# A change to a kernel

A Trainium2 kernel in raw Bass. Each change is traced through the code before it is run; then its result is given, and at the end why.

## The inputs

From the reference program:

~~~python
D_MODEL = 1024
BATCH = 1
SEQ = 1024
DEPTH = 1
HEAD_DIM = 64
NSA_HEADS = 8
NSA_KV = 2
SWA_HEADS = 8
SWA_KV = 2
SWA_WINDOW = 128
NSA_CMP_LEN = 32
NSA_CMP_STRIDE = 16
NSA_CMP_HIDDEN = 4 * HEAD_DIM
NSA_SEL_LEN = 64
NSA_TOP_N = 16
NSA_WINDOW = 512
BLOCK_Q = 128
SEL_Q_BLOCK = 64
D_FF = 4 * D_MODEL
LN_EPS = 1e-5
NEG_INF = -1e30
FORCE_SCORE = 1e9
NSA_Q = NSA_HEADS * HEAD_DIM
NSA_KVW = NSA_KV * HEAD_DIM
SWA_Q = SWA_HEADS * HEAD_DIM
SWA_KVW = SWA_KV * HEAD_DIM
IN_SIZES = (NSA_Q, NSA_KVW, NSA_KVW, NSA_KVW, NSA_KVW, NSA_KVW, NSA_KVW, 3 * NSA_HEADS, SWA_Q, SWA_KVW, SWA_KVW, D_MODEL, D_MODEL)
IN_COLS = sum(IN_SIZES)
kernel_name = "nsa_swa_sink_hybrid_deepnorm"
_drawn_inputs = setup_inputs
def setup_inputs(seed: int = 0) -> dict:
    key = jax.random.key(seed)
    ks = jax.random.split(key, 18)
    beta = (8.0 * DEPTH) ** -0.25
    def nrm(k, shape, scale):
        return jax.random.normal(k, shape, jnp.float32) * scale
    return {
        "x": nrm(ks[0], (BATCH, SEQ, D_MODEL), 1.0),
        "w_in": nrm(ks[1], (DEPTH, D_MODEL, IN_COLS), D_MODEL ** -0.5),
        "cmp_pos_k": nrm(ks[2], (DEPTH, NSA_CMP_LEN, HEAD_DIM), 0.02),
        "cmp_w1_k": nrm(ks[3], (DEPTH, NSA_CMP_LEN, HEAD_DIM, NSA_CMP_HIDDEN), (NSA_CMP_LEN * HEAD_DIM) ** -0.5),
        "cmp_w2_k": nrm(ks[4], (DEPTH, NSA_CMP_HIDDEN, HEAD_DIM), NSA_CMP_HIDDEN ** -0.5),
        "cmp_pos_v": nrm(ks[5], (DEPTH, NSA_CMP_LEN, HEAD_DIM), 0.02),
        "cmp_w1_v": nrm(ks[6], (DEPTH, NSA_CMP_LEN, HEAD_DIM, NSA_CMP_HIDDEN), (NSA_CMP_LEN * HEAD_DIM) ** -0.5),
        "cmp_w2_v": nrm(ks[7], (DEPTH, NSA_CMP_HIDDEN, HEAD_DIM), NSA_CMP_HIDDEN ** -0.5),
        "sink_logits": nrm(ks[8], (DEPTH, SWA_HEADS), 0.5),
        "w_branch_a": nrm(ks[9], (DEPTH, NSA_Q, D_MODEL), beta * NSA_Q ** -0.5),
        "w_branch_b": nrm(ks[10], (DEPTH, SWA_Q, D_MODEL), beta * SWA_Q ** -0.5),
        "w_out": nrm(ks[11], (DEPTH, D_MODEL, D_MODEL), beta * D_MODEL ** -0.5),
        "ln1_g": 1.0 + nrm(ks[12], (DEPTH, D_MODEL), 0.02),
        "ln1_b": nrm(ks[13], (DEPTH, D_MODEL), 0.02),
        "w_up": nrm(ks[14], (DEPTH, D_MODEL, D_FF), D_MODEL ** -0.5),
        "w_down": nrm(ks[15], (DEPTH, D_FF, D_MODEL), beta * D_FF ** -0.5),
        "ln2_g": 1.0 + nrm(ks[16], (DEPTH, D_MODEL), 0.02),
        "ln2_b": nrm(ks[17], (DEPTH, D_MODEL), 0.02),
    }
def setup_inputs(seed=0):
    import zlib
    import numpy as np
    out = dict(_drawn_inputs(seed))
    spreads = {}
    factors = {'cmp_pos_k': 8.0,
     'cmp_w1_k': 8.0,
     'cmp_w2_k': 7.933,
     'cmp_pos_v': 8.0,
     'cmp_w1_v': 3.642,
     'sink_logits': 8.0,
     'ln1_g': 2.774,
     'ln2_g': 8.172,
     'ln2_b': 8.219,
     'ln1_b': 6.667}
    for name, (base, spread) in spreads.items():
        noise = np.random.default_rng([zlib.crc32(name.encode()), seed]).standard_normal(out[name].shape)
        drawn = base * np.exp(spread * noise) if base else spread * noise
        out[name] = __import__('jax').numpy.asarray(drawn.astype(out[name].dtype))
    for name, factor in factors.items():
        out[name] = (out[name] * factor).astype(out[name].dtype)
    return out
~~~

## The kernel

This version passes the check below. Parts that the changes do not touch are left out, as marked.

~~~python
from contextlib import ExitStack
import numpy as np
import concourse.bass as bass
from concourse import mybir
F32 = mybir.dt.float32
F32R = mybir.dt.float32r
ALU = mybir.AluOpType
ACT = mybir.ActivationFunctionType
P = 128
SEQ = 1024
D_MODEL = 1024
HEAD_DIM = 64
HEADS = 8
KV = 2
R = HEADS // KV
CMP_LEN = 32
CMP_STRIDE = 16
CMP_HIDDEN = 4 * HEAD_DIM
SWA_WINDOW = 128
NSA_WINDOW = 512
D_FF = 4 * D_MODEL
LN_EPS = 1e-5
MASKED = 2.0 ** 100
ALPHA = 2.0 ** 0.25
QB = SEQ // P
KT = D_MODEL // P
HALF = 512
CB = 64
CT = CMP_LEN * HEAD_DIM // P
BRANCHES = 3
CHUNK = 2
CHUNKS = D_FF // (CHUNK * P)
KVW = KV * HEAD_DIM
COL_QA = 0
COL_KC = HEADS * HEAD_DIM
COL_VC = COL_KC + KVW
COL_KS = COL_VC + KVW
COL_VS = COL_KS + KVW
COL_KW = COL_VS + KVW
COL_VW = COL_KW + KVW
COL_GA = COL_VW + KVW
COL_QB = COL_GA + BRANCHES * HEADS
COL_KB = COL_QB + HEADS * HEAD_DIM
COL_VB = COL_KB + KVW
COL_GATE_A = COL_VB + KVW
COL_GATE_B = COL_GATE_A + D_MODEL
SLOPES = [2.0 ** (-8.0 * (i + 1) / (2 * HEADS)) for i in range(2 * HEADS)]
GATES = 2 * D_MODEL // P
TURNS = {"swa": 1, "nsa": 3}
PT_RING = 4
HANDOVER = 0.15
GELU_IN = (2.0 / np.pi) ** 0.5
def mixer(u):
    return "swa" if u["kind"] == "swa" else "nsa"
def at_least(engine, sem, count):
    if not (isinstance(count, int) and count <= 0):
        engine.wait_ge(sem, count)
def attention_units():
    units, step, part, seg, block = [], 0, 0, 0, 0
# ... lines 60 to 95 left out
def attention_orders(units, mixer, q_free, score_free, block_free):
    def cost(kind, u, i):
        if kind in ("scores", "maxima", "exp", "scale"):
            keys = [s["keys"] for s in u["parts"][i]]
            return {"scores": sum(2 * max(0.11, n / 2400) for n in keys), "maxima": sum(0.07 + n / 960 for n in keys),
                    "exp": sum(0.31 + n / 1200 for n in keys), "scale": sum(0.25 + n / 1200 for n in keys)}[kind]
        return {"stage_high": 0.85, "stage_low": 0.85, "sinks": 0.1, "sums": 0.08, "turn": 0.43, "high": 0.5,
                "low": 0.62, "weigh": 0.43, "out_low": 0.5, "out": 0.7, "split_high": 1.0, "split_low": 1.15,
                "branch_high": 1.0, "branch_low": 1.15,
                "gate_piece": 1.3, "gate_out": 1.1}[kind]
    engines = {"pe": ("weigh", "turn", "scores", "gate_piece"),
               "act": ("split_high", "gate_out", "out_low", "high", "exp", "stage_high"),
               "dve": ("split_low", "out", "low", "sums", "stage_low", "maxima"),
               "pool": ("scale", "sinks")}
    if mixer == "nsa":
        engines = {"pe": ("weigh", "turn", "scores"),
                   "act": ("out_low", "high", "exp", "stage_high", "branch_high"),
                   "dve": ("out", "low", "sums", "stage_low", "maxima", "branch_low"), "pool": ("scale",)}
    steps = [u for u in units if u["first_of_step"]]
    parts = [(u, i) for u in units for i in range(len(u["parts"]))]
    blocks = [(u, i) for u in units for i in range(len(u["blocks"]))]
    swa = [u for u in units if u["kind"] == "swa"]
    ends_of_step = [u for u in units if u["last_of_step"]]
    work = {"stage_high": [(u, 0) for u in steps], "stage_low": [(u, 0) for u in steps],
            "out_low": [(u, 0) for u in ends_of_step], "out": [(u, 0) for u in ends_of_step], "sinks": [(u, 0) for u in swa],
            **{k: parts for k in ("scores", "maxima", "exp", "sums", "scale")},
            **{k: blocks for k in ("turn", "high", "low", "weigh")}, "gate_piece": [(None, n) for n in range(GATES * KT)],
# ... lines 123 to 130 left out
        work.update(branch_high=[(None, 0)], branch_low=[(None, 0)])
        ends.update(branch_high=[], branch_low=[])
# ... lines 133 to 148 left out
    orders = {engine: [] for engine in engines}
    while any(len(ends[kind]) < len(work[kind]) for kind in work):
        ready = []
        for engine, kinds in engines.items():
# ... lines 153 to 160 left out
        start, _, engine, kind, n = min(ready)
# ... lines 162 to 166 left out
def layer(nc, x, w_in, pos_k, w1_k, w2_k, pos_v, w1_v, w2_v, sinks, w_branch_a, w_branch_b, w_out,
# ... lines 168 to 171 left out
    def sb(name, at, shape, dt=F32):
        return nc.alloc_sbuf_tensor_at(name, shape, dt, offset=base + int(at * kb_))
    def sem(name):
        return ctx.enter_context(nc.semaphore(name))
    ident = sb("ident", 0, [P, P])
# ... lines 177 to 191 left out
    w_hi = [sb(f"w_hi{i}", 42 + 4 * i, [P, KT, P], F32R) for i in range(2)]
    w_lo = [sb(f"w_lo{i}", 50 + 4 * i, [P, KT, P], F32R) for i in range(2)]
    xh = sb("xh", 58, [P, KT, SEQ], F32R)
    xl = sb("xl", 90, [P, KT, SEQ], F32R)
# ... lines 196 to 213 left out
    hh = sb("hh", 58, [P, KT, SEQ], F32R)
    hl = sb("hl", 90, [P, KT, SEQ], F32R)
# ... lines 216 to 231 left out
    acc = sb("acc", 122, [P, QB, D_MODEL])
# ... lines 233 to 253 left out
    gates_dram = nc.dram_tensor("gates", [2, KT, P, SEQ], F32, kind="Internal").ap()
# ... lines 255 to 257 left out
    ps = ctx.enter_context(nc.psum_tensor("ps", [P, 8, HALF], F32))
    def wide(bank):
        return ps[:, bank:bank + 2, :].rearrange("p a b -> p (a b)")
    def score_row(part):
        first, banks = score_bank[part]
        return ps[:, first:first + banks, :].rearrange("p a b -> p (a b)")
    def tiles(bank):
        return ps[:, bank:bank + 2, :].rearrange("p a (b c) -> p (a b) c", c=P)
    SCORE_BANKS = {"swa": (4, 5), "nsa": (0, 1, 2, 3)}
    TURN_BANKS = {"swa": (6,), "nsa": (4, 5, 6)}
    OUT_BANK = 7
    HIDDEN_BANK, SMALL_BANK = 6, 7
    Y_BANK = ((0, 2), (4, 6))
    const_ready = sem("const_ready")
    window_masks_ready = sem("window_masks_ready")
    masks_ready = sem("masks_ready")
    pool_step = sem("pool_step")
    small_in = sem("small_in")
    sinks_in = sem("sinks_in")
    cmp_w_in = sem("cmp_w_in")
    x_in = [sem(f"x_in{i}") for i in range(2)]
    x_turned = [sem(f"x_turned{i}") for i in range(2)]
    xh_ready = [sem(f"xh_ready{i}") for i in range(2)]
    xl_ready = [sem(f"xl_ready{i}") for i in range(2)]
    w_loaded = [sem(f"w_loaded{i}") for i in range(2)]
    w_hi_ready = [sem(f"w_hi_ready{i}") for i in range(2)]
    w_lo_ready = [sem(f"w_lo_ready{i}") for i in range(2)]
    product_done = [sem(f"product_done{i}") for i in range(2)]
# ... lines 286 to 348 left out
    z_ready = [sem(f"z_ready{i}") for i in range(2)]
# ... lines 350 to 365 left out
    h_turned = sem("h_turned")
    hh_ready = sem("hh_ready")
    hl_ready = sem("hl_ready")
# ... lines 369 to 380 left out
        before = last_unit_of.get(u["buffer"])
# ... lines 382 to 397 left out
    orders = {m: attention_orders(units, m, q_free, [parts for parts, _ in scores_free],
                                  [u["buffer_free"] for u in units]) for m in SCORE_BANKS}
    SWA_STEPS = sum(u["kind"] == "swa" for u in units)
    SWA_BLOCKS = sum(len(u["blocks"]) for u in units if u["kind"] == "swa")
    SWA_SEGS = sum(len(u["segs"]) for u in units if u["kind"] == "swa")
    def probs(u):
        return {"swa": p_swa[u["step"] % 2], "slc": p_slc, "wc": p_wc}[u["kind"]]
    def slope(u, s):
        return float(SLOPES[(0 if u["kind"] == "swa" else HEADS) + R * u["g"] + s["r"]])
    def turn_bank(u, t):
        return TURN_BANKS[mixer(u)][t % TURNS[mixer(u)]]
    def query_scale(u, r):
        return float(np.float32(-HEAD_DIM ** -0.5 / slope(u, {"r": r})))
    def table(u, s):
        if s["what"] == "cmp":
            return t_cmp[:, u["qb"], :]
        t = {"slc": t_slc, "win": t_win, "swa": t_swa}[s["what"]]
        return t[:, s["table0"]:s["table0"] + s["keys"]]
    def heads_out(u):
        return qb_ if u["kind"] == "swa" else qa
    W_COLS = ([COL_KB, COL_VB] + [COL_QB + j * P for j in range(4)]
              + [col + j * P for j in range(KT) for col in (COL_GATE_A, COL_GATE_B)]
              + [COL_KC, COL_VC] + [COL_QA + j * P for j in range(4)] + [COL_KS, COL_VS, COL_KW, COL_VW, COL_GA])
    GATE_USE = 3
    NSA_USE = GATE_USE + KT
    UP_USE = ((len(W_COLS) + 1) // 2, len(W_COLS) // 2)
    def wait_taken(engine, slot, uses):
        if GATE_USE < uses <= NSA_USE:
            engine.wait_ge(gate_copied[slot], uses - GATE_USE)
        elif uses > 0:
            engine.wait_ge(product_taken[slot], uses if uses <= GATE_USE else uses - KT)
    SHIFTED_BY_POOL = QB - 2
    def columns(w, col):
        return w[0, :, bass.ds(col, P)].rearrange("(k p) c -> p k c", p=P)
# ... lines 432 to 434 left out
        def load_x(n, slot, tile, loaded, used):
            at_least(sp, used[slot], n)
            sp.dma_start(x_raw[slot][:, :], x[0, bass.ds(tile * P, P), :]).then_inc(loaded[slot], 16)
        def load_w(slot, n, src):
            at_least(sp, w_lo_ready[slot], n)
            sp.dma_start(w_raw[slot][:, :, :], src).then_inc(w_loaded[slot], 16)
        def load_row(slot, n, src):
            at_least(sp, row_lo_ready[slot], n)
            sp.dma_start(row_raw[slot][:, :], src).then_inc(row_loaded[slot], 16)
# ... lines 444 to 447 left out
        def load_block(b):
            load_w(b % 2, b // 2, columns(w_in, W_COLS[b]))
# ... lines 450 to 457 left out
        def store_gates(j):
            for side in range(2):
                sp.wait_ge(gate_copied[side], j + 1)
                sp.dma_start(gates_dram[side, j, :, :], gate_raw[side][:, :]).then_inc(gate_stored[side], 16)
# ... lines 462 to 480 left out
        def load_branches(j):
            slot = j % 2
            for side, w in enumerate((w_branch_a, w_branch_b)):
                sp.dma_start(w_raw[slot][:, 4 * side:4 * side + 4, :], columns(w, j * P)).then_inc(wb_loaded[slot], 16)
        def load_gates(j):
            for side in range(2):
                sp.dma_start(sg[j % 2][:, side, :], gates_dram[side, j, :, :]).then_inc(gates_back[j % 2], 16)
# ... lines 488 to 503 left out
        for slot in range(2):
# ... lines 505 to 515 left out
        for slot in range(CHUNK):
            load_row(slot, 0, w_down[0, slot * P:(slot + 1) * P, :])
        for slot in range(CHUNK):
# ... lines 519 to 527 left out
        for slot in range(CHUNK):
# ... lines 529 to 537 left out
    def _(pool):
# ... lines 539 to 559 left out
        def place_sinks(u):
            at_least(pool, probs_turned, u["buffer_free"])
            keys = u["parts"][0][0]["keys"]
            pool.tensor_copy(probs(u)[:, :, keys], sink_neg[:, R * u["g"]:R * (u["g"] + 1)]).then_inc(sinks_placed, 1)
        def scale_probs(u, part):
            pool.wait_ge(scale_ready, u["part0"] + part + 1)
            for s in u["parts"][part]:
                row = probs(u)[:, s["r"], s["at"]:s["at"] + s["keys"]]
                gate_col = BRANCHES * (R * u["g"] + s["r"]) + {"cmp": 0, "slc": 1, "win": 2, "swa": 0}[s["what"]]
                pool.tensor_scalar(row, row, row_s[mixer(u)][:, u["number"] % 2, s["column"]:s["column"] + 1],
                                   1.0 if u["kind"] == "swa" else gate[:, u["qb"], gate_col:gate_col + 1],
                                   ALU.mult, ALU.mult).then_inc(probs_ready, 1)
# ... lines 572 to 610 left out
        def norm_affine(t):
            pool.wait_ge(normed, t + 1)
            pool.tensor_tensor(acc[:, t, :], acc[:, t, :], ln_g[:, :], ALU.mult).then_inc(ln_scaled, 1)
            pool.wait_ge(ln_scaled, t + 1)
            pool.tensor_tensor(acc[:, t, :], acc[:, t, :], ln_b[:, :], ALU.add).then_inc(ln_done, 1)
        pool.wait_ge(ln_in, 32)
        for t in range(QB):
            norm_affine(t)
        for t in range(QB):
            pool.wait_ge(h_turned, t + 1)
            pool.tensor_scalar(acc[:, t, :], acc[:, t, :], ALPHA, 1.0, ALU.mult, ALU.mult).then_inc(residual_ready, 1)
        with pool.Fori(0, CHUNKS) as c:
            for slot in range(CHUNK):
# ... lines 624 to 627 left out
        for t in range(SHIFTED_BY_POOL):
            pool.wait_ge(scaled2, t + 1)
            pool.tensor_tensor(acc[:, t, :], acc[:, t, :], ln_b[:, :], ALU.add).then_inc(out_ready, 1)
    @block.scalar
    def _(act):
        def split_x(n, slot, tile):
            act.wait_ge(x_turned[slot], n + 1)
            act.activation(xh[:, :, bass.ds(tile * P, P)], tiles(4 + 2 * slot), ACT.Copy).then_inc(xh_ready[slot], 1)
        def split_w(slot, n):
            act.wait_ge(w_loaded[slot], (n + 1) * 16)
            at_least(act, product_done[slot], n)
            act.activation(w_hi[slot][:, :, :], w_raw[slot][:, :, :], ACT.Copy).then_inc(w_hi_ready[slot], 1)
        split_x(0, 0, 0)
        split_x(0, 1, 1)
        with act.Fori(1, QB // 2) as i:
            for slot in range(2):
                split_x(i, slot, i * 2 + slot)
        def keys_high(what, slot, n):
            act.wait_ge(product_done[slot], n + 1)
            for g in range(KV):
                rows = slice(g * HEAD_DIM, (g + 1) * HEAD_DIM)
                for to in range(2):
                    act.activation(k_hi[what][to * HEAD_DIM:(to + 1) * HEAD_DIM, g, :], wide(2 * slot)[rows, :],
                                   ACT.Copy).then_inc(kv_hi_ready, 1)
        def values_high(what, i):
            act.wait_ge(v_turned, i + 1)
            for g in range(KV):
                act.activation(v_hl[what][:, :, g, 0:HEAD_DIM], tiles(4)[:, :, g * HEAD_DIM:(g + 1) * HEAD_DIM],
                               ACT.Copy).then_inc(v_hi_ready, 1)
        def product_out(dst, slot, n):
            act.wait_ge(product_done[slot], n + 1)
            act.activation(dst, wide(2 * slot), ACT.Copy).then_inc(product_taken[slot], 1)
        split_w(0, 0)
        split_w(1, 0)
        split_w(0, 1)
        keys_high("swa", 0, 0)
        split_w(1, 1)
        product_out(vT[:, :], 1, 0)
        for i in range(2):
            product_out(qb_[:, 2 * i, :], 0, i + 1)
            split_w(0, i + 2)
            if i == 0:
                values_high("swa", 0)
            split_w(1, i + 2)
        def stage_queries(u):
            step = u["step"]
            at_least(act, scores_done, q_free[step])
            for r in range(R):
                rows = slice((r % 2) * HEAD_DIM, (r % 2 + 1) * HEAD_DIM)
                act.activation(q_st[mixer(u)][step % 2][rows, r, :],
                               heads_out(u)[rows, 2 * u["g"] + r // 2, u["qb"] * P:(u["qb"] + 1) * P],
                               ACT.Copy, scale=query_scale(u, r)).then_inc(q_hi_ready, 1)
        def exps(u, part):
            p, m = probs(u), mixer(u)
            for s in u["parts"][part]:
                n = u["number"] % 2
                c = s["column"]
                act.wait_ge(row_max, s["number"] + 1)
                if u["kind"] == "swa":
                    act.wait_ge(sinks_placed, u["step"] + 1)
                row = p[:, s["r"], s["at"]:s["at"] + s["keys"] + (u["kind"] == "swa")]
                act.activation(row, row, ACT.Exp, scale=-1.0, bias=m_neg[m][:, n, c:c + 1],
                               accum_out=row_l[m][:, n, c:c + 1]).then_inc(exp_done, 1)
        def turned_high(u, i):
            t, m = u["block0"] + i, mixer(u)
            rows = CB if u["blocks"][i][0] == "cmp" else P
            act.wait_ge(probs_turned, t + 1)
            at_least(act, values_done, t - PT_RING + 1)
            act.activation(pt_hi[m][t % PT_RING][0:rows, :, :],
                           ps[0:rows, turn_bank(u, t), :].rearrange("p (r q) -> p r q", r=R),
                           ACT.Copy).then_inc(pt_hi_ready, 1)
        def outputs_low(u):
            act.wait_ge(values_done, u["block0"] + len(u["blocks"]))
            at_least(act, o_ready, 2 * u["step"])
            act.activation(o_sum[mixer(u)][0:HEAD_DIM, :, :],
                           ps[HEAD_DIM:P, OUT_BANK, :].rearrange("p (r q) -> p r q", r=R),
                           ACT.Copy).then_inc(o_low_ready, 1)
        def branch_high(slot, i):
            act.wait_ge(wb_loaded[slot], i * 32 + 32)
            at_least(act, y_done[0], i * 2 + (slot - 1) if not isinstance(i, int) or i else 0)
            act.activation(w_hi[slot][:, :, :], w_raw[slot][:, :, :], ACT.Copy).then_inc(wb_hi_ready[slot], 1)
        def gate_out(b):
            side, j = b % 2, b // 2
            act.wait_ge(product_done[side], GATE_USE + j + 1)
            at_least(act, gate_stored[side], 16 * j)
            act.activation(gate_raw[side][:, :], wide(2 * side), ACT.Copy).then_inc(gate_copied[side], 1)
# ... lines 714 to 771 left out
        def merge(i, more):
            for slot in range(2):
                act.wait_ge(gates_back[slot], i * 32 + 32)
                act.activation(sg[slot][:, :, :], sg[slot][:, :, :], ACT.Sigmoid).then_inc(sg_ready[slot], 1)
                act.wait_ge(wo_loaded, i * 32 + 16 * (slot + 1))
                act.activation(wo_hi[:, i * 2 + slot, :], wo_raw[:, :], ACT.Copy).then_inc(wo_hi_ready, 1)
                if more:
                    branch_high(slot, i + 1)
        act.wait_ge(o_ready, 2 * STEPS)
        act.wait_ge(values_done, BLOCKS)
        for half in range(2):
            act.activation(oah[:, 2 * half:2 * half + 2, :], qa[:, 2 * half:2 * half + 2, :],
                           ACT.Copy).then_inc(oa_hi_ready, 1)
        merge(0, True)
        with act.Fori(1, KT // 2 - 1) as i:
            merge(i, True)
        merge(KT // 2 - 1, False)
        def stage_merged(slot, n, tile):
            at_least(act, mix_done[slot], n)
            act.activation(mst_hi[slot][:, :, :], merged[:, :, bass.ds(tile * P, P)],
                           ACT.Copy).then_inc(mst_hi_ready[slot], 1)
        def deviation(slot, count):
            act.wait_ge(var_ready, count + 1)
            act.activation(rstd[:, slot, 0:1], mv[:, slot, 1:2], ACT.Sqrt, bias=eps[:, :]).then_inc(std_ready, 1)
        act.wait_ge(y_done[1], KT)
        act.wait_ge(merged_ready, KT - 1)
        for slot in range(2):
            act.activation(mst_hi[slot][:, 0:KT - 1, :], merged[:, 0:KT - 1, slot * P:(slot + 1) * P],
                           ACT.Copy).then_inc(mst_head_hi, 1)
        act.wait_ge(merged_ready, KT)
        for slot in range(2):
            act.activation(mst_hi[slot][:, KT - 1, :], merged[:, KT - 1, slot * P:(slot + 1) * P],
                           ACT.Copy).then_inc(mst_hi_ready[slot], 1)
        act.wait_ge(y_done[0], KT)
        split_w(0, UP_USE[0])
        with act.Fori(0, QB // 2 - 1) as i:
            for slot in range(2):
                deviation(slot, i * 2 + slot)
                stage_merged(slot, i + 1, (i + 1) * 2 + slot)
        for slot in range(2):
            deviation(slot, QB - 2 + slot)
        split_w(1, UP_USE[1])
        act.wait_ge(mix_done[1], QB // 2)
        for t in range(QB):
            act.wait_ge(h_turned, t + 1)
            act.activation(hh[:, :, t * P:(t + 1) * P], tiles(4 + 2 * (t % 2)), ACT.Copy).then_inc(hh_ready, 1)
        def relu_out(slot, c):
            act.wait_ge(product_done[slot], c + (UP_USE[slot] + 1))
            at_least(act, usq_ready[slot], c)
            act.activation(relu[slot][:, :], wide(2 * slot), ACT.Relu).then_inc(relu_ready[slot], 1)
        def hidden_high(slot, c, parity):
            act.wait_ge(usq_ready[slot], c + 1)
            at_least(act, down_done, (c - 1) * 16)
            act.activation(uh[parity][:, slot, :], usq[slot][:, :], ACT.Copy).then_inc(uh_ready[slot], 1)
        def down_weights(c):
            for slot in range(CHUNK):
                act.wait_ge(row_loaded[slot], (c + 1) * 16)
                at_least(act, down_done, c * 16)
                act.activation(wd_hi[slot][:, :], row_raw[slot][:, :], ACT.Copy).then_inc(row_hi_ready[slot], 1)
        def mlp_step(c, parity, ups, splits):
            down_weights(c)
            if ups:
                for slot in range(CHUNK):
                    if splits:
                        split_w(slot, c + (UP_USE[slot] + 2))
                    relu_out(slot, c + 1)
                for slot in range(CHUNK):
                    hidden_high(slot, c + 1, 1 - parity)
        for slot in range(CHUNK):
            split_w(slot, UP_USE[slot] + 1)
            relu_out(slot, 0)
        for slot in range(CHUNK):
# ... lines 844 to 851 left out
        def deviation2(t):
            act.wait_ge(var2_ready, t + 1)
            act.activation(rstd2[:, t, 0:1], mv2[:, t, 1:2], ACT.Sqrt, bias=eps[:, :]).then_inc(std2_ready, 1)
# ... lines 855 to 862 left out
    def _(dve):
        def split_x(n, slot, tile):
            dve.wait_ge(xh_ready[slot], n + 1)
            cols = bass.ds(tile * P, P)
            dve.tensor_tensor(xl[:, :, cols], tiles(4 + 2 * slot), xh[:, :, cols],
                              ALU.subtract).then_inc(xl_ready[slot], 1)
        def split_w(slot, n):
            dve.wait_ge(w_hi_ready[slot], n + 1)
            dve.tensor_tensor(w_lo[slot][:, :, :], w_raw[slot][:, :, :], w_hi[slot][:, :, :],
                              ALU.subtract).then_inc(w_lo_ready[slot], 1)
        dve.wait_ge(pos_turned, 1)
        dve.tensor_copy(posT[:, :], ps[:, SMALL_BANK, 0:2 * CT]).then_inc(pos_ready, 1)
        split_x(0, 0, 0)
        split_x(0, 1, 1)
        with dve.Fori(1, QB // 2) as i:
            for slot in range(2):
                split_x(i, slot, i * 2 + slot)
        def keys_low(what, slot, number):
            dve.wait_ge(kv_hi_ready, 4 * number + 4)
            for g in range(KV):
                rows = slice(g * HEAD_DIM, (g + 1) * HEAD_DIM)
                for to in range(2):
                    last = dve.tensor_tensor(k_lo[what][to * HEAD_DIM:(to + 1) * HEAD_DIM, g, :], wide(2 * slot)[rows, :],
                                             k_hi[what][rows, g, :], ALU.subtract)
                    last.then_inc(product_taken[slot] if g and to else kv_lo_ready, 1)
        def values_low(what, number):
            dve.wait_ge(v_hi_ready, 2 * number + 2)
            for g in range(KV):
                dve.tensor_tensor(v_hl[what][:, :, g, HEAD_DIM:P], tiles(4)[:, :, g * HEAD_DIM:(g + 1) * HEAD_DIM],
                                  v_hl[what][:, :, g, 0:HEAD_DIM], ALU.subtract).then_inc(v_lo_ready, 1)
        def product_out(dst, slot, n):
            dve.wait_ge(product_done[slot], n + 1)
            dve.tensor_copy(dst, wide(2 * slot)).then_inc(product_taken[slot], 1)
        split_w(0, 0)
        split_w(1, 0)
        split_w(0, 1)
        keys_low("swa", 0, 0)
        split_w(1, 1)
        dve.wait_ge(sinks_in, 16)
        dve.tensor_scalar(sink_neg[:, :], sink_row[:, :], -1.0, None, ALU.mult).then_inc(consts_done, 1)
        split_w(0, 2)
        values_low("swa", 0)
        product_out(qb_[:, 1, :], 1, 1)
        split_w(1, 2)
# ... lines 907 to 910 left out
        def stage_queries(u):
            step = u["step"]
            for r in range(R):
                rows = slice((r % 2) * HEAD_DIM, (r % 2 + 1) * HEAD_DIM)
                other = slice((1 - r % 2) * HEAD_DIM, (2 - r % 2) * HEAD_DIM)
                dve.wait_ge(q_hi_ready, R * step + r + 1)
                dve.scalar_tensor_tensor(
                    out=q_st[mixer(u)][step % 2][other, r, :],
                    in0=heads_out(u)[rows, 2 * u["g"] + r // 2, u["qb"] * P:(u["qb"] + 1) * P],
                    scalar=query_scale(u, r), in1=q_st[mixer(u)][step % 2][rows, r, :],
                    op0=ALU.mult, op1=ALU.subtract).then_inc(q_lo_ready, 1)
        def maxima(u, part):
            p = probs(u)
            at_least(dve, probs_turned, u["buffer_free"])
            dve.wait_ge(scores_done, u["part0"] + part + 1)
            row = score_row(u["part0"] + part)
            for s in u["parts"][part]:
                c, h = s["column"], R * u["g"] + s["r"]
                start = sink_neg[:, h:h + 1] if u["kind"] == "swa" else 3e38
                dve.tensor_tensor_reduce(out=p[:, s["r"], s["at"]:s["at"] + s["keys"]],
                                         in0=row[:, s["score0"]:s["score0"] + s["keys"]],
                                         in1=table(u, s), scale=slope(u, s), scalar=start, op0=ALU.add, op1=ALU.min,
                                         accum_out=m_neg[mixer(u)][:, u["number"] % 2, c:c + 1]).then_inc(row_max, 1)
        def one_over_sums(u, part):
            n, segs = u["number"] % 2, u["parts"][part]
            dve.wait_ge(exp_done, segs[-1]["number"] + 1)
            cols = slice(segs[0]["column"], segs[-1]["column"] + 1)
            dve.reciprocal(row_s[mixer(u)][:, n, cols], row_l[mixer(u)][:, n, cols]).then_inc(scale_ready, 1)
        def turned_low(u, i):
            t = u["block0"] + i
            rows = CB if u["blocks"][i][0] == "cmp" else P
            dve.wait_ge(pt_hi_ready, t + 1)
            dve.tensor_tensor(pt_lo[mixer(u)][t % PT_RING][0:rows, :, :], ps[0:rows, turn_bank(u, t), :].rearrange("p (r q) -> p r q", r=R),
                              pt_hi[mixer(u)][t % PT_RING][0:rows, :, :], ALU.subtract).then_inc(pt_lo_ready, 1)
        def outputs(u):
            dve.wait_ge(o_low_ready, u["step"] + 1)
            both = ps[0:HEAD_DIM, OUT_BANK, :].rearrange("p (a b q) -> p b a q", b=2, q=P)
            low = o_sum[mixer(u)][0:HEAD_DIM, :, :].rearrange("p (a b) q -> p b a q", b=2)
            for odd in range(2):
                dve.tensor_tensor(heads_out(u)[odd * HEAD_DIM:(odd + 1) * HEAD_DIM, 2 * u["g"]:2 * u["g"] + 2,
                                               u["qb"] * P:(u["qb"] + 1) * P],
                                  both[:, odd], low[:, odd], ALU.add).then_inc(o_ready, 1)
        def branch_low(slot, i):
            dve.wait_ge(wb_hi_ready[slot], i + 1)
            dve.tensor_tensor(w_lo[slot][:, :, :], w_raw[slot][:, :, :], w_hi[slot][:, :, :],
                              ALU.subtract).then_inc(wb_lo_ready[slot], 1)
# ... lines 957 to 1021 left out
        def merge(i, more):
            for slot in range(2):
                dve.wait_ge(wo_hi_ready, i * 2 + (slot + 1))
                dve.tensor_tensor(wo_lo[:, i * 2 + slot, :], wo_raw[:, :], wo_hi[:, i * 2 + slot, :],
                                  ALU.subtract).then_inc(wo_lo_ready, 1)
                dve.wait_ge(sg_ready[slot], i + 1)
                for side in (1, 0):
                    dve.wait_ge(y_done[side], i * 2 + (slot + 1))
                    dve.tensor_tensor(sg[slot][:, side, :], sg[slot][:, side, :], wide(Y_BANK[slot][side]),
                                      ALU.mult).then_inc(gated[slot], 1)
                if more:
                    branch_low(slot, i + 1)
        for half in range(2):
# ... lines 1035 to 1041 left out
        def split_row(slot, n, lo, hi):
            dve.wait_ge(row_hi_ready[slot], n + 1)
            dve.tensor_tensor(lo, row_raw[slot][:, :], hi, ALU.subtract).then_inc(row_lo_ready[slot], 1)
        def stage_merged(slot, n, tile):
            dve.wait_ge(mst_hi_ready[slot], n + 1)
            dve.tensor_tensor(mst_lo[slot][:, :, :], merged[:, :, bass.ds(tile * P, P)], mst_hi[slot][:, :, :],
                              ALU.subtract).then_inc(mst_lo_ready[slot], 1)
        STEPS_OF_NORM = 3
        def norm(t, slot, count):
            for half in range(2):
                dve.bn_stats(bn[:, slot, half, :], acc[:, t, half * HALF:(half + 1) * HALF]).then_inc(ln_step, 1)
            dve.wait_ge(ln_step, count * STEPS_OF_NORM + 2)
            dve.bn_aggr(mv[:, slot, :], bn[:, slot, :, :].rearrange("p a b -> p (a b)")).then_inc(var_ready, 1)
            dve.wait_ge(std_ready, count + 1)
            dve.reciprocal(rstd[:, slot, 1:2], rstd[:, slot, 0:1]).then_inc(ln_step, 1)
            dve.wait_ge(ln_step, count * STEPS_OF_NORM + 3)
            dve.tensor_scalar(acc[:, t, :], acc[:, t, :], mv[:, slot, 0:1], rstd[:, slot, 1:2],
                              ALU.subtract, ALU.mult).then_inc(normed, 1)
        def add_residual(slot, n, t):
            dve.wait_ge(xres_in[slot], (n + 1) * 16)
            dve.wait_ge(mix_done[slot], n + 1)
            dve.scalar_tensor_tensor(out=acc[:, t, :], in0=x_raw[slot][:, :], scalar=ALPHA, in1=wide(2 * slot),
                                     op0=ALU.mult, op1=ALU.add).then_inc(z_ready[slot], 1)
            dve.wait_ge(z_ready[slot], n + 1)
        for slot in range(2):
            dve.wait_ge(mst_head_hi, slot + 1)
# ... lines 1068 to 1072 left out
        for slot in range(2):
# ... lines 1074 to 1079 left out
                add_residual(slot, i, i * 2 + slot)
                norm(i * 2 + slot, slot, i * 2 + slot)
                stage_merged(slot, i + 1, (i + 1) * 2 + slot)
        for slot in range(2):
            add_residual(slot, QB // 2 - 1, QB - 2 + slot)
            norm(QB - 2 + slot, slot, QB - 2 + slot)
        split_w(1, UP_USE[1])
        for t in range(QB):
            dve.wait_ge(hh_ready, t + 1)
            dve.tensor_tensor(hl[:, :, t * P:(t + 1) * P], tiles(4 + 2 * (t % 2)), hh[:, :, t * P:(t + 1) * P],
                              ALU.subtract).then_inc(hl_ready, 1)
        def hidden_low(slot, c, parity):
            dve.wait_ge(uh_ready[slot], c + 1)
            dve.tensor_tensor(ul[parity][:, slot, :], usq[slot][:, :], uh[parity][:, slot, :],
                              ALU.subtract).then_inc(ul_ready[slot], 1)
        def add_down(c, q):
            dve.wait_ge(down_done, c * 16 + (q + 1))
            cols = acc[:, q // 2, (q % 2) * HALF:(q % 2 + 1) * HALF]
            dve.tensor_tensor(cols, cols, ps[:, 4 + q % 4, :], ALU.add).then_inc(down_added, 1)
        def mlp_step(c, parity, ups, splits):
            for slot in range(CHUNK):
                split_row(slot, c, wd_lo[slot][:, :], wd_hi[slot][:, :])
            if splits:
                for slot in range(CHUNK):
                    split_w(slot, c + (UP_USE[slot] + 2))
            if ups:
                hidden_low(0, c + 1, 1 - parity)
            for q in range(16):
                if ups and q == 3:
                    hidden_low(1, c + 1, 1 - parity)
                add_down(c, q)
        for slot in range(CHUNK):
            dve.sem_inc(ul_ready[slot], 1)
        for slot in range(CHUNK):
            split_w(slot, UP_USE[slot] + 1)
        for slot in range(CHUNK):
# ... lines 1116 to 1121 left out
        for slot in range(CHUNK):
            split_row(slot, CHUNKS - 1, wd_lo[slot][:, :], wd_hi[slot][:, :])
        def statistics(t):
            dve.wait_ge(down_added, 16 * (CHUNKS - 1) + 2 * t + 2)
            for half in range(2):
                dve.bn_stats(bn2[:, t, half, :], acc[:, t, half * HALF:(half + 1) * HALF]).then_inc(stats_ready, 1)
        def mean_and_variance(t):
            dve.wait_ge(stats_ready, 2 * t + 2)
            dve.bn_aggr(mv2[:, t, :], bn2[:, t, :, :].rearrange("p a b -> p (a b)")).then_inc(var2_ready, 1)
        def scale_and_shift(t):
            dve.wait_ge(std2_ready, t + 1)
            dve.reciprocal(rstd2[:, t, 1:2], rstd2[:, t, 0:1]).then_inc(rstd2_step, 1)
            dve.wait_ge(rstd2_step, t + 1)
            dve.tensor_scalar(rstd2[:, t, 2:3], mv2[:, t, 0:1], rstd2[:, t, 1:2], -1.0,
                              ALU.mult, ALU.mult).then_inc(shift_ready, 1)
        def scale_rows(t):
            dve.wait_ge(normed2, t + 1)
            dve.tensor_tensor(acc[:, t, :], acc[:, t, :], ln_g[:, :], ALU.mult).then_inc(scaled2, 1)
        def shift_rows(t):
            dve.wait_ge(scaled2, t + 1)
            dve.tensor_tensor(acc[:, t, :], acc[:, t, :], ln_b[:, :], ALU.add).then_inc(late_out_ready, 1)
        dve.wait_ge(ln_in, 64)
        for t in range(QB):
# ... lines 1145 to 1158 left out
    def _(pe):
        def turn_x(n, slot):
            pe.wait_ge(x_in[slot], (n + 1) * 16)
            at_least(pe, xl_ready[slot], n)
            for k in range(KT):
                last = pe.transpose(tiles(4 + 2 * slot)[:, k, :], x_raw[slot][:, k * P:(k + 1) * P], ident[:, :])
            last.then_inc(x_turned[slot], 1)
        def product_piece(slot, n, k, hi, lo, taken):
            if k == 0:
                pe.wait_ge(w_lo_ready[slot], n + 1)
                if taken:
                    wait_taken(pe, slot, taken)
            for p, (w, a) in enumerate(((w_hi, hi), (w_hi, lo), (w_lo, hi))):
                for half in range(2):
                    last = pe.matmul(ps[:, 2 * slot + half, :], w[slot][:, k, :],
                                     a[:, k, half * HALF:(half + 1) * HALF],
                                     start=(k == 0 and p == 0), stop=(k == KT - 1 and p == 2))
            if k == KT - 1:
                last.then_inc(product_done[slot], 1)
        def product(slot, n, hi, lo, taken):
            for k in range(KT):
                product_piece(slot, n, k, hi, lo, taken)
        def project(slot, n):
            product(slot, n, xh, xl, n)
        pe.wait_ge(const_ready, 1)
        pe.wait_ge(small_in, 32)
        pe.transpose(ps[:, SMALL_BANK, 0:2 * CT], pos_nat[:, :], ident[0:2 * CT, 0:2 * CT]).then_inc(pos_turned, 1)
        turn_x(0, 0)
        pe.wait_ge(pos_ready, 1)
        turn_x(0, 1)
        with pe.Fori(1, QB // 2) as i:
            for slot in range(2):
                turn_x(i, slot)
        for slot in range(2):
            pe.wait_ge(xl_ready[slot], QB // 2)
        project(0, 0)
        project(1, 0)
        project(0, 1)
        def turn_values(src, number, slot, n):
            wait_taken(pe, slot, n + 1)
            at_least(pe, v_lo_ready, 2 * number)
            for k in range(QB):
                last = pe.transpose(tiles(4)[:, k, :], src[:, k * P:(k + 1) * P], ident[:, :])
            last.then_inc(v_turned, 1)
        turn_values(vT, 0, 1, 0)
        project(1, 1)
        project(0, 2)
        project(1, 2)
        def in_banks(start, count):
            edges = [start] + [e for e in (HALF, 2 * HALF) if start < e < start + count] + [start + count]
            return [(a - start, b - a) for a, b in zip(edges, edges[1:])]
        def scores(u, part):
            number = u["part0"] + part
            row = score_row(number)
            pe.wait_ge(q_lo_ready, R * (u["step"] + 1))
            at_least(pe, row_max, scores_free[number][1])
            for s in u["parts"][part]:
                for c, n in in_banks(s["score0"], s["keys"]):
                    for k in (k_hi, k_lo):
                        last = pe.matmul(row[:, s["score0"] + c:s["score0"] + c + n],
                                         q_st[mixer(u)][u["step"] % 2][:, s["r"], :],
                                         k[s["what"]][:, u["g"], s["key0"] + c:s["key0"] + c + n],
                                         start=(k is k_hi), stop=(k is k_lo))
            last.then_inc(scores_done, 1)
        def turn_probs(u, i):
            t = u["block0"] + i
            what, _, at = u["blocks"][i]
            rows = CB if what == "cmp" else P
            pe.wait_ge(probs_ready, u["seg0"] + len(u["segs"]))
            at_least(pe, pt_lo_ready, t + 1 - TURNS[mixer(u)])
            for r in range(R):
                last = pe.transpose(ps[0:rows, turn_bank(u, t), r * P:(r + 1) * P], probs(u)[:, r, at:at + rows],
                                    ident[:, :])
            last.then_inc(probs_turned, 1)
        def weigh_values(u, i):
            t = u["block0"] + i
# ... lines 1235 to 1246 left out
        def attention(m):
            for what, u, i in orders[m]["pe"]:
                if what == "scores":
                    scores(u, i)
                elif what == "turn":
                    turn_probs(u, i)
                elif what == "weigh":
                    weigh_values(u, i)
                else:
                    b, k = divmod(i, KT)
                    n = GATE_USE + b // 2
                    product_piece(b % 2, n, k, xh, xl, n)
        pe.wait_ge(kv_lo_ready, 3)
        pe.wait_ge(v_lo_ready, 2)
        for slot in range(2):
# ... lines 1262 to 1301 left out
        for slot in range(2):
# ... lines 1303 to 1309 left out
        def merge(i):
            for slot in range(2):
                pe.wait_ge(wb_lo_ready[slot], i + 1)
                at_least(pe, gated[slot], i * 2)
                for side, hi, lo in ((1, obh, obl), (0, oah, oal)):
                    if side == 0 and slot == 0:
                        pe.wait_ge(oa_lo_ready, 2)
                    for k in range(4):
                        for p, (w, a) in enumerate(((w_hi, hi), (w_hi, lo), (w_lo, hi))):
                            for half in range(2):
                                last = pe.matmul(ps[:, Y_BANK[slot][side] + half, :], w[slot][:, 4 * side + k, :],
                                                 a[:, k, half * HALF:(half + 1) * HALF],
                                                 start=(k == 0 and p == 0), stop=(k == 3 and p == 2))
                    last.then_inc(y_done[side], 1)
        merge(0)
        with pe.Fori(1, KT // 2) as i:
            merge(i)
        def mix(n, slot, head_first=False):
            if head_first:
                pe.wait_ge(mst_head_lo, slot + 1)
            else:
                pe.wait_ge(mst_lo_ready[slot], n + 1)
            at_least(pe, z_ready[slot], n)
            for k in range(KT):
                if head_first and k == KT - 1:
                    pe.wait_ge(mst_lo_ready[slot], 1)
                for p, (a, w) in enumerate(((mst_hi, wo_hi), (mst_hi, wo_lo), (mst_lo, wo_hi))):
                    for half in range(2):
                        last = pe.matmul(ps[:, 2 * slot + half, :], a[slot][:, k, :],
                                         w[:, k, half * HALF:(half + 1) * HALF],
                                         start=(k == 0 and p == 0), stop=(k == KT - 1 and p == 2))
            last.then_inc(mix_done[slot], 1)
        pe.wait_ge(gated[0], KT)
        pe.wait_ge(wo_lo_ready, KT)
        mix(0, 0, True)
        mix(0, 1, True)
        with pe.Fori(1, QB // 2) as i:
            for slot in range(2):
                mix(i, slot)
        for t in range(QB):
            pe.wait_ge(ln_done, t + 1)
            at_least(pe, hl_ready, t - 1)
            for k in range(KT):
                last = pe.transpose(tiles(4 + 2 * (t % 2))[:, k, :], acc[:, t, k * P:(k + 1) * P], ident[:, :])
            last.then_inc(h_turned, 1)
        def up(c):
            for slot in range(CHUNK):
                at_least(pe, relu_ready[slot], c)
                product(slot, c + UP_USE[slot], hh, hl, 0)
        def down(c, parity):
            for slot in range(CHUNK):
                pe.wait_ge(row_lo_ready[slot], c + 1)
                pe.wait_ge(ul_ready[slot], c + 2)
            for q in range(16):
                if q >= 4:
                    pe.wait_ge(down_added, c * 16 + (q - 3))
                else:
                    at_least(pe, down_added, c * 16 + (q - 3) if not isinstance(c, int) or c else 0)
                tile, half = q // 2, q % 2
                for f in range(CHUNK):
                    for p, (a, w) in enumerate(((uh, wd_hi), (uh, wd_lo), (ul, wd_hi))):
                        last = pe.matmul(ps[:, 4 + q % 4, :], a[parity][:, f, tile * P:(tile + 1) * P],
                                         w[f][:, half * HALF:(half + 1) * HALF],
                                         start=(f == 0 and p == 0), stop=(f == CHUNK - 1 and p == 2))
                last.then_inc(down_done, 1)
        pe.wait_ge(hl_ready, QB)
        for slot in range(2):
            pe.wait_ge(z_ready[slot], QB // 2)
        up(0)
        up(1)
        down(0, 0)
        up(2)
        down(1, 1)
        with pe.Fori(1, CHUNKS // 2 - 1) as i:
            up(i * 2 + 1)
            down(i * 2, 0)
            up(i * 2 + 2)
            down(i * 2 + 1, 1)
# ... lines 1388 to 1391 left out
_INS = ["x", "w_in", "cmp_pos_k", "cmp_w1_k", "cmp_w2_k", "cmp_pos_v", "cmp_w1_v", "cmp_w2_v", "sink_logits",
        "w_branch_a", "w_branch_b", "w_out", "ln1_g", "ln1_b", "w_up", "w_down", "ln2_g", "ln2_b"]
def kernel(**inputs):
    import concourse.bacc as bacc
    from concourse.bass_utils import run_bass_kernel_spmd
    nc = bacc.Bacc("TRN2", target_bir_lowering=False, num_devices=1)
    arrays = {f"in_{name}": np.ascontiguousarray(inputs[name]) for name in _INS}
    args = [nc.dram_tensor(name, a.shape, mybir.dt.from_np(a.dtype), kind="ExternalInput").ap()
            for name, a in arrays.items()]
    args.append(nc.dram_tensor("out_h", (1, SEQ, D_MODEL), F32, kind="ExternalOutput").ap())
    layer(nc, *args)
    return run_bass_kernel_spmd(nc, [arrays], core_ids=[0]).results[0]["out_h"]
~~~

## The check

Each version is built for the chip and then run in the instruction-level simulator with its race detector on. The run must end, and the outputs must be finite and agree with the reference within bounds. A version can fail by a data race, a semaphore race, a deadlock, NaN or inf, wrong values, a read of memory that it has not written, or a refusal by the build. The simulator fills memory that was never written with NaN and refuses most reads of bytes that still belong to an earlier tile.

## Change 1, to the kernel above

~~~diff
--- before.py
+++ after.py
@@ -108,9 +108,9 @@
                "dve": ("split_low", "out", "low", "sums", "stage_low", "maxima"),
                "pool": ("scale", "sinks")}
     if mixer == "nsa":
-        engines = {"pe": ("weigh", "turn", "scores"),
+        engines = {"pe": ("turn", "weigh", "scores"),
                    "act": ("out_low", "high", "exp", "stage_high", "branch_high"),
-                   "dve": ("out", "low", "sums", "stage_low", "maxima", "branch_low"), "pool": ("scale",)}
+                   "dve": ("out", "low", "sums", "maxima", "stage_low", "branch_low"), "pool": ("scale",)}
     steps = [u for u in units if u["first_of_step"]]
     parts = [(u, i) for u in units for i in range(len(u["parts"]))]
     blocks = [(u, i) for u in units for i in range(len(u["blocks"]))]
@@ -267,6 +267,7 @@
     TURN_BANKS = {"swa": (6,), "nsa": (4, 5, 6)}
     OUT_BANK = 7
     HIDDEN_BANK, SMALL_BANK = 6, 7
+    H_BANK = (4, 6, 0, 2, 4, 6, 4, 6)
     Y_BANK = ((0, 2), (4, 6))
     const_ready = sem("const_ready")
     window_masks_ready = sem("window_masks_ready")
@@ -637,11 +638,10 @@
             act.wait_ge(w_loaded[slot], (n + 1) * 16)
             at_least(act, product_done[slot], n)
             act.activation(w_hi[slot][:, :, :], w_raw[slot][:, :, :], ACT.Copy).then_inc(w_hi_ready[slot], 1)
-        split_x(0, 0, 0)
-        split_x(0, 1, 1)
-        with act.Fori(1, QB // 2) as i:
-            for slot in range(2):
-                split_x(i, slot, i * 2 + slot)
+        for tile in range(QB):
+            split_x(tile // 2, tile % 2, tile)
+            if tile in (3, 4):
+                split_w(tile - 3, 0)
         def keys_high(what, slot, n):
             act.wait_ge(product_done[slot], n + 1)
             for g in range(KV):
@@ -657,8 +657,6 @@
         def product_out(dst, slot, n):
             act.wait_ge(product_done[slot], n + 1)
             act.activation(dst, wide(2 * slot), ACT.Copy).then_inc(product_taken[slot], 1)
-        split_w(0, 0)
-        split_w(1, 0)
         split_w(0, 1)
         keys_high("swa", 0, 0)
         split_w(1, 1)
@@ -814,7 +812,7 @@
         act.wait_ge(mix_done[1], QB // 2)
         for t in range(QB):
             act.wait_ge(h_turned, t + 1)
-            act.activation(hh[:, :, t * P:(t + 1) * P], tiles(4 + 2 * (t % 2)), ACT.Copy).then_inc(hh_ready, 1)
+            act.activation(hh[:, :, t * P:(t + 1) * P], tiles(H_BANK[t]), ACT.Copy).then_inc(hh_ready, 1)
         def relu_out(slot, c):
             act.wait_ge(product_done[slot], c + (UP_USE[slot] + 1))
             at_least(act, usq_ready[slot], c)
@@ -872,11 +870,10 @@
                               ALU.subtract).then_inc(w_lo_ready[slot], 1)
         dve.wait_ge(pos_turned, 1)
         dve.tensor_copy(posT[:, :], ps[:, SMALL_BANK, 0:2 * CT]).then_inc(pos_ready, 1)
-        split_x(0, 0, 0)
-        split_x(0, 1, 1)
-        with dve.Fori(1, QB // 2) as i:
-            for slot in range(2):
-                split_x(i, slot, i * 2 + slot)
+        for tile in range(QB):
+            split_x(tile // 2, tile % 2, tile)
+            if tile in (3, 4):
+                split_w(tile - 3, 0)
         def keys_low(what, slot, number):
             dve.wait_ge(kv_hi_ready, 4 * number + 4)
             for g in range(KV):
@@ -893,8 +890,6 @@
         def product_out(dst, slot, n):
             dve.wait_ge(product_done[slot], n + 1)
             dve.tensor_copy(dst, wide(2 * slot)).then_inc(product_taken[slot], 1)
-        split_w(0, 0)
-        split_w(1, 0)
         split_w(0, 1)
         keys_low("swa", 0, 0)
         split_w(1, 1)
@@ -1086,7 +1081,7 @@
         split_w(1, UP_USE[1])
         for t in range(QB):
             dve.wait_ge(hh_ready, t + 1)
-            dve.tensor_tensor(hl[:, :, t * P:(t + 1) * P], tiles(4 + 2 * (t % 2)), hh[:, :, t * P:(t + 1) * P],
+            dve.tensor_tensor(hl[:, :, t * P:(t + 1) * P], tiles(H_BANK[t]), hh[:, :, t * P:(t + 1) * P],
                               ALU.subtract).then_inc(hl_ready, 1)
         def hidden_low(slot, c, parity):
             dve.wait_ge(uh_ready[slot], c + 1)
@@ -1175,6 +1170,12 @@
                                      start=(k == 0 and p == 0), stop=(k == KT - 1 and p == 2))
             if k == KT - 1:
                 last.then_inc(product_done[slot], 1)
+        def half_product(slot, half, tiles_of_k, hi, lo):
+            for k in tiles_of_k:
+                for p, (w, a) in enumerate(((w_hi, hi), (w_hi, lo), (w_lo, hi))):
+                    last = pe.matmul(ps[:, 2 * slot + half, :], w[slot][:, k, :], a[:, k, half * HALF:(half + 1) * HALF],
+                                     start=(k == 0 and p == 0), stop=(k == KT - 1 and p == 2))
+            return last
         def product(slot, n, hi, lo, taken):
             for k in range(KT):
                 product_piece(slot, n, k, hi, lo, taken)
@@ -1186,13 +1187,19 @@
         turn_x(0, 0)
         pe.wait_ge(pos_ready, 1)
         turn_x(0, 1)
-        with pe.Fori(1, QB // 2) as i:
-            for slot in range(2):
-                turn_x(i, slot)
+        turn_x(1, 0)
+        turn_x(1, 1)
+        for slot in range(2):
+            pe.wait_ge(xl_ready[slot], 2)
+        for slot in range(2):
+            pe.wait_ge(w_lo_ready[slot], 1)
+            for part in range(2):
+                half_product(slot, 0, range(part * KT // 2, (part + 1) * KT // 2), xh, xl)
+                turn_x(2 + slot, part)
         for slot in range(2):
             pe.wait_ge(xl_ready[slot], QB // 2)
-        project(0, 0)
-        project(1, 0)
+        for slot in range(2):
+            half_product(slot, 1, range(KT), xh, xl).then_inc(product_done[slot], 1)
         project(0, 1)
         def turn_values(src, number, slot, n):
             wait_taken(pe, slot, n + 1)
@@ -1346,12 +1353,17 @@
         with pe.Fori(1, QB // 2) as i:
             for slot in range(2):
                 mix(i, slot)
-        for t in range(QB):
+        def turn_h(t):
             pe.wait_ge(ln_done, t + 1)
-            at_least(pe, hl_ready, t - 1)
+            if t >= 4:
+                pe.wait_ge(hl_ready, t - 3 if t < 6 else t - 1)
+            elif t >= 2:
+                pe.wait_ge(z_ready[t - 2], QB // 2)
             for k in range(KT):
-                last = pe.transpose(tiles(4 + 2 * (t % 2))[:, k, :], acc[:, t, k * P:(k + 1) * P], ident[:, :])
+                last = pe.transpose(tiles(H_BANK[t])[:, k, :], acc[:, t, k * P:(k + 1) * P], ident[:, :])
             last.then_inc(h_turned, 1)
+        for t in range(QB - 2):
+            turn_h(t)
         def up(c):
             for slot in range(CHUNK):
                 at_least(pe, relu_ready[slot], c)
@@ -1372,10 +1384,14 @@
                                          w[f][:, half * HALF:(half + 1) * HALF],
                                          start=(f == 0 and p == 0), stop=(f == CHUNK - 1 and p == 2))
                 last.then_inc(down_done, 1)
+        pe.wait_ge(hl_ready, QB // 2)
+        for slot in range(2):
+            pe.wait_ge(w_lo_ready[slot], UP_USE[slot] + 1)
+            half_product(slot, 0, range(KT), hh, hl)
+            turn_h(QB - 2 + slot)
         pe.wait_ge(hl_ready, QB)
         for slot in range(2):
-            pe.wait_ge(z_ready[slot], QB // 2)
-        up(0)
+            half_product(slot, 1, range(KT), hh, hl).then_inc(product_done[slot], 1)
         up(1)
         down(0, 0)
         up(2)
~~~

### Trace

1. The hunks, in diff order.
   - `attention_orders`, nsa: swaps "turn" with "weigh" on pe, and "maxima" with "stage_low" on dve.
   - `H_BANK = (4, 6, 0, 2, 4, 6, 4, 6)` is added, naming bank pairs.
   - act: the x loop is unrolled, `split_w(0, 0)` follows tile 3 and `split_w(1, 0)` follows tile 4; the later calls go. `hh` reads `tiles(H_BANK[t])`.
   - dve: the same unroll and the same move; `hl` reads `tiles(H_BANK[t])`.
   - pe: adds `half_product`. First use: columns 0..511 of weight blocks 0 and 1 run between `turn_x` calls, columns 512..1023 afterwards. `turn_h` replaces the h loop, tiles 6 and 7 go between half products, and `up(0)` becomes half products. The final `z_ready` waits move into `turn_h`.

2. Order tables. Each engine's list comes from `while any(...)` with `min(ready)`; its readiness lines are left out, so how kind order enters the key cannot be read. Do the printed waits depend on list position?
   - `turn_probs` waits `probs_ready` and `pt_lo_ready >= t + 1 - 3`, so a bank of (4, 5, 6) is rewritten only after its low part is read.
   - `turned_high` waits `values_done >= t - 3` for the ring of 4.
   - `maxima` waits `probs_turned` and `scores_done`; `stage_queries` on dve waits `q_hi_ready`, which act raises only after `scores_done`.

   These counts protect the data wherever the two kinds sit. The `weigh_values` body is left out and decides nothing further here.

3. x phase on pe. Tiles 0..3 are turned by `turn_x(0, 0)`, `(0, 1)`, `(1, 0)`, `(1, 1)`, with `pos_ready` still before the write to banks 6-7, where SMALL_BANK lies. Then `xl_ready[slot] >= 2` on both slots means tiles 0..3 are split, which is exactly columns 0..511. For slot 0, `w_lo_ready[0] >= 1`, then k = 0..3 into bank 0, `turn_x(2, 0)` (tile 4), k = 4..7 into bank 0, `turn_x(2, 1)` (tile 5). Slot 1 uses bank 2 with tiles 6 and 7: `turn_x(3, 0)`, `turn_x(3, 1)`. The pairing n = 2 + slot, slot = part gives tile 2n + part, matching act's `split_x(tile // 2, tile % 2, tile)`.

4. Does a transpose between the two parts break the group? The transposes write banks 4-7 and the group is open in bank 0 or 2. The Trainium skill's PSUM page gives the clearing matmul's zero region as its own 2 KiB bank on the quadrants written. `start` appears once, at k = 0, p = 0, and `range(4, 8)` carries none. The second halves start in banks 1 and 3, so the first halves keep their sums.

5. Can pe, act and dve wait in a ring?
   - act after tile 3 runs `split_w(0, 0)`, needing `w_loaded[0] >= 16`; `product_done` is skipped at n = 0. dve follows with `w_lo_ready[0] = 1`. pe needs only that before `turn_x(2, 0)`.
   - act's tile 4 needs `x_turned[0] >= 3`, raised by `turn_x(2, 0)`; then comes `split_w(1, 0)`, which dve turns into `w_lo_ready[1] = 1`.
   - pe waits on that after `turn_x(2, 1)`, whose own wait `xl_ready[1] >= 2` is met. Tile 5 follows without needing pe beyond transposes already queued; tiles 6 and 7 need `turn_x(3, 0)` and `turn_x(3, 1)`, behind pe's wait on `w_lo_ready[1]`; `turn_x(3, 0)` waits `xl_ready[0] >= 3`, tile 4, which dve has passed, and `turn_x(3, 1)` waits `xl_ready[1] >= 3`, tile 5.

   Those three close.

6. The remaining partner is the load queue. `turn_x(2, 0)` now sits behind `w_loaded[0]`, and x loads wait `used[slot]`, so a queue placing `load_block(0)` after the x load with n = 3 would stall: that load would need a turn behind the missing weights. The order of those calls is left out. No printed line places the first weight load behind the last x loads, so this remains an open risk rather than a finding.

7. Counts after the x phase. Each slot's second half increments `product_done[slot]` once, giving 1, and follows `xl_ready >= 4` on both. The first half was issued earlier, and the skill's TensorE page states that matmuls complete in program order, so the one increment covers both banks. `keys_high` waits 1 and reads `wide(0)`. `split_w(0, 1)` waits `product_done[0] >= 1` before rewriting `w_hi[0]`, and dve rewrites `w_lo[0]` only after `w_hi_ready`. No reader is overtaken.

8. h tiles, by banks and predecessors.
   - t = 0 (banks 4-5) and t = 1 (6-7): earlier users are the merge products; pe already passed `gated[0] >= KT` and the mix waits, and these two have the same banks and `ln_done` waits as the old loop, whose `at_least` count was nonpositive there.
   - t = 2 (banks 0-1) waits `z_ready[0] >= 4`; t = 3 (banks 2-3) waits `z_ready[1] >= 4`. That is dve's fourth `add_residual`, the last read of `wide(2 * slot)`.
   - t = 4 waits `hl_ready >= 1` (tile 0 left bank 4), t = 5 waits 2 (tile 1).
   - t = 6 waits 5 (tile 4), t = 7 waits 6 (tile 5).

   dve's `hl` follows act's `hh`, so both readers are finished with the bank. Act and dve on neighbouring tiles use different pairs.

9. First up product. Is bank 0 still being read when `half_product(0, 0, ...)` starts? `hl_ready >= 4` covers tile 2 in banks 0-1 and tile 3 in banks 2-3, and also supplies columns 0..511 of `hh` and `hl`. Weights: `W_COLS` has 6 + 16 + 2 + 4 + 5 = 33 entries, so `UP_USE = (17, 16)`; the waits are `w_lo_ready[0] >= 18` and `w_lo_ready[1] >= 17`. On dve, `split_w(1, UP_USE[1])` is printed before the `hl` loop. Slot 0's call is in left-out lines; act's is printed before its norm loop, and nothing in dve's printed stretch between that call and the `UP_USE[slot] + 1` calls holds it, so in-order counting puts it earlier.

10. Tiles 6 and 7 write banks 4-7 while banks 0 and 2 hold sums, so nothing collides. `hl_ready >= QB` precedes the second halves into banks 1 and 3. `product_done[0]` reaches 18, `relu_out(0, 0)` waits 0 + 18; slot 1 reaches 17 and waits 17. `up(1)` then waits `relu_ready >= 1`. The removed `z_ready` waits are met at t = 2 and 3. `down(0, 0)` into banks 4-7 comes after all `hl` reads. Pool scales `acc[:, t, :]` only after `h_turned >= t + 1`, still raised in tile order 0..7.

11. Legality. The new matmuls write 512 fp32 columns, one bank each, with the operands the old product used; `tiles` views stay PSUM reads by act and dve. `last` is returned and carries the increment.

12. Weighing. The riskiest new access is the half product into bank 0 while h tiles are still moving; `pe.wait_ge(hl_ready, QB // 2)` closes it, and `z_ready[t - 2]` closes the earlier reuse of banks 0-3. No printed line gives a race, a wrong count or a cycle. The unseen load order is the residual doubt, a possible deadlock. The forecast is a pass.

Verdict before the run: it passes the check (chance of passing: 82 in 100).

### Result

The version passed the check.

## Why change 1 passed

A near version failed with a data race:

~~~text
PsumBankConflict: PSUM bank conflict (core 0): PE WRITE(ps) and the earlier Activation READ(ps) both use PSUM bank 2, partitions 0-31, and nothing orders them: the earlier instruction is Activation instruction #741 and engine PE is only synchronized with Activation instructions through #740.
Prior Instruction I-2858 : ACT Activation wait:S[h_turned]>=8 out=[dt.float32r@hh_112_set+896:[[8192, 128], [1024, 8], [1, 128]]] in=[dt.float32@ps_set+1024:[[4096, 128], [1, 1024]], 0, 1, 0] func=ActivationFunctionType.Copy  update:S[hh_ready]++1
[cut]
~~~

From that version to this one:

~~~diff
--- before.py
+++ after.py
@@ -268,5 +268,5 @@
     OUT_BANK = 7
     HIDDEN_BANK, SMALL_BANK = 6, 7
-    H_BANK = (4, 6, 0, 2)
+    H_BANK = (4, 6, 0, 2, 4, 6, 4, 6)
     Y_BANK = ((0, 2), (4, 6))
     const_ready = sem("const_ready")
@@ -813,5 +813,5 @@
         for t in range(QB):
             act.wait_ge(h_turned, t + 1)
-            act.activation(hh[:, :, t * P:(t + 1) * P], tiles(H_BANK[t % 4]), ACT.Copy).then_inc(hh_ready, 1)
+            act.activation(hh[:, :, t * P:(t + 1) * P], tiles(H_BANK[t]), ACT.Copy).then_inc(hh_ready, 1)
         def relu_out(slot, c):
             act.wait_ge(product_done[slot], c + (UP_USE[slot] + 1))
@@ -1082,5 +1082,5 @@
         for t in range(QB):
             dve.wait_ge(hh_ready, t + 1)
-            dve.tensor_tensor(hl[:, :, t * P:(t + 1) * P], tiles(H_BANK[t % 4]), hh[:, :, t * P:(t + 1) * P],
+            dve.tensor_tensor(hl[:, :, t * P:(t + 1) * P], tiles(H_BANK[t]), hh[:, :, t * P:(t + 1) * P],
                               ALU.subtract).then_inc(hl_ready, 1)
         def hidden_low(slot, c, parity):
@@ -1354,12 +1354,15 @@
             for slot in range(2):
                 mix(i, slot)
-        for t in range(QB):
+        def turn_h(t):
             pe.wait_ge(ln_done, t + 1)
-            at_least(pe, hl_ready, t - 3)
-            if t in (2, 3):
+            if t >= 4:
+                pe.wait_ge(hl_ready, t - 3 if t < 6 else t - 1)
+            elif t >= 2:
                 pe.wait_ge(z_ready[t - 2], QB // 2)
             for k in range(KT):
-                last = pe.transpose(tiles(H_BANK[t % 4])[:, k, :], acc[:, t, k * P:(k + 1) * P], ident[:, :])
+                last = pe.transpose(tiles(H_BANK[t])[:, k, :], acc[:, t, k * P:(k + 1) * P], ident[:, :])
             last.then_inc(h_turned, 1)
+        for t in range(QB - 2):
+            turn_h(t)
         def up(c):
             for slot in range(CHUNK):
@@ -1382,13 +1385,12 @@
                                          start=(f == 0 and p == 0), stop=(f == CHUNK - 1 and p == 2))
                 last.then_inc(down_done, 1)
-        pe.wait_ge(hl_ready, QB - 1)
-        for half in range(2):
-            if half == 1:
-                pe.wait_ge(hl_ready, QB)
-            for slot in range(2):
-                pe.wait_ge(w_lo_ready[slot], UP_USE[slot] + 1)
-                last = half_product(slot, half, range(KT), hh, hl)
-                if half == 1:
-                    last.then_inc(product_done[slot], 1)
+        pe.wait_ge(hl_ready, QB // 2)
+        for slot in range(2):
+            pe.wait_ge(w_lo_ready[slot], UP_USE[slot] + 1)
+            half_product(slot, 0, range(KT), hh, hl)
+            turn_h(QB - 2 + slot)
+        pe.wait_ge(hl_ready, QB)
+        for slot in range(2):
+            half_product(slot, 1, range(KT), hh, hl).then_inc(product_done[slot], 1)
         up(1)
         down(0, 0)
~~~

The easiest place to break is the first up product. `half_product(slot, 0, range(KT), hh, hl)` writes bank 0, then bank 2, while h tiles are still being split. `H_BANK = (4, 6, 0, 2, 4, 6, 4, 6)` puts only tiles 2 and 3 in those pairs. `pe.wait_ge(hl_ready, QB // 2)` is 4, so dve has finished tiles 0 to 3, and act before it. Tiles 6 and 7 go to banks 4-7, and `pe.wait_ge(hl_ready, QB)` precedes the second halves.

The near version used `H_BANK[t % 4]`, which put tile 6 in banks 0-1 and tile 7 in banks 2-3, behind `pe.wait_ge(hl_ready, QB - 1)`. Seven covers tiles 0 to 6 only. The slot 1 first half then writes bank 2 while act may still read tile 7. The message agrees: the Activation waits `h_turned` 8, writes `hh` at +896 (7 × 128) and reads `ps` at +1024 (2 × 512). The printed text does not name the PE instruction, but between tile 7's transposes and `pe.wait_ge(hl_ready, QB)` that half product is the only write of pe to bank 2.

The deciding rule comes from the message, and the skill's PSUM page agrees: two engines on one bank and quadrant must be ordered.

On a chip. No chip run of this version is shown, and a pass in the simulator leaves that open.

The trace in hindsight. The forecast was right. Step 9 decided it: `hl_ready` at 4 covers tiles 2 and 3, the tenants of banks 0-3.

Step 8 gives one support that does not reach its banks: for banks 4-7 it says "pe already passed `gated[0] >= KT`". That semaphore counts slot 0, whose `Y_BANK` is (0, 2), banks 0-3; banks 4-7 belong to slot 1 and `gated[1]`. They are covered by `ln_done`, raised after dve's `normed`, which follows dve's merge reads on its in-order queue. The step also named the `ln_done` waits, so its conclusion stands.

Step 2's "decides nothing further" about `weigh_values`, step 6 and the dve slot 0 split in step 9 rested on left-out lines. The run settles step 6's load-order doubt: there was no deadlock.

To carry over. When a matmul is started early among tiles still being evacuated, list which tile last held each PSUM bank it writes and check that the wait's count includes that tile, separately for every slot's bank.
